# A change to a kernel

A Trainium2 kernel in raw Bass. Each change is traced through the code before it is run; then its result is given, and at the end why.

## The inputs

From the reference program:

~~~python
D_MODEL = 2048
BATCH = 1
SEQ = 256
DEPTH = 2
N_MIXERS = 2
HEAD_DIM = 128
MIX_WIDTH = D_MODEL
N_MEM_HEADS = 4
N_MIX_HEADS = (MIX_WIDTH - N_MEM_HEADS * HEAD_DIM) // HEAD_DIM
N_KV_GROUPS = 2
HEADS_PER_GROUP = N_MIX_HEADS // N_KV_GROUPS
N_MEM = 256
Q_BLOCK = 128
CMP_LEN = 32
CMP_STRIDE = 16
CMP_HIDDEN = 2 * HEAD_DIM
SEL_BLOCK = 64
N_SEL = 16
WINDOW = 512
N_BRANCH = 3
D_FF = 5632
CONV_WIDTH = 3
ROPE_THETA = 10000.0
NORM_EPS = 1e-6
SB_COLS = 3 * N_MIX_HEADS * HEAD_DIM + N_MEM_HEADS * HEAD_DIM
NSA_COLS = (N_MIX_HEADS * HEAD_DIM + 6 * N_KV_GROUPS * HEAD_DIM
            + N_BRANCH * N_MIX_HEADS + N_MEM_HEADS * HEAD_DIM)
kernel_name = "hybrid_stickbreak_nsa_memory_convffn"
_drawn_inputs = setup_inputs
def setup_inputs(seed: int = 0) -> dict:
    key = jax.random.key(seed)
    ks = jax.random.split(key, 16)
    f32 = jnp.float32
    n_sb = len(range(0, DEPTH, N_MIXERS))
    n_nsa = len(range(1, DEPTH, N_MIXERS))
    def normal(k, shape, scale):
        return jax.random.normal(k, shape, f32) * scale
    positions = (jax.random.randint(ks[2], (BATCH, 1), 0, 4096, dtype=jnp.int32)
                 + jnp.arange(SEQ, dtype=jnp.int32)[None, :])
    return {
        "x": normal(ks[0], (BATCH, SEQ, D_MODEL), 1.0),
        "mem": normal(ks[1], (BATCH, N_MEM, D_MODEL), 1.0),
        "positions": positions,
        "norm_g": 1.0 + normal(ks[3], (DEPTH, 5, D_MODEL), 0.05),
        "w_in_sb": normal(ks[4], (n_sb, D_MODEL, SB_COLS), D_MODEL ** -0.5),
        "w_in_nsa": normal(ks[5], (n_nsa, D_MODEL, NSA_COLS), D_MODEL ** -0.5),
        "cmp_pe": normal(ks[6], (n_nsa, 2, CMP_LEN, HEAD_DIM), 0.1),
        "cmp_w1": normal(ks[7], (n_nsa, 2, CMP_LEN * HEAD_DIM, CMP_HIDDEN), (CMP_LEN * HEAD_DIM) ** -0.5),
        "cmp_w2": normal(ks[8], (n_nsa, 2, CMP_HIDDEN, HEAD_DIM), CMP_HIDDEN ** -0.5),
        "w_mem_kv": normal(ks[9], (DEPTH, D_MODEL, 2 * N_MEM_HEADS * HEAD_DIM), D_MODEL ** -0.5),
        "w_o": normal(ks[10], (DEPTH, MIX_WIDTH, D_MODEL), MIX_WIDTH ** -0.5),
        "w_ffn_gate": normal(ks[11], (DEPTH, D_MODEL, D_FF), D_MODEL ** -0.5),
        "w_ffn_up": normal(ks[12], (DEPTH, D_MODEL, D_FF), D_MODEL ** -0.5),
        "ffn_conv_w": normal(ks[13], (DEPTH, CONV_WIDTH, D_FF), CONV_WIDTH ** -0.5),
        "ffn_conv_b": normal(ks[14], (DEPTH, D_FF), 0.01),
        "w_ffn_down": normal(ks[15], (DEPTH, D_FF, D_MODEL), D_FF ** -0.5),
    }
def setup_inputs(seed=0):
    import zlib
    import numpy as np
    out = dict(_drawn_inputs(seed))
    spreads = {}
    factors = {'ffn_conv_b': 7.036}
    for name, (base, spread) in spreads.items():
        noise = np.random.default_rng([zlib.crc32(name.encode()), seed]).standard_normal(out[name].shape)
        drawn = base * np.exp(spread * noise) if base else spread * noise
        out[name] = __import__('jax').numpy.asarray(drawn.astype(out[name].dtype))
    for name, factor in factors.items():
        out[name] = (out[name] * factor).astype(out[name].dtype)
    return out
~~~

## The kernel

This version passes the check below. Parts that the changes do not touch are left out, as marked.

~~~python
import itertools
from contextlib import ExitStack
import numpy as np
import concourse.bass as bass
from concourse import mybir
F32 = mybir.dt.float32
F32R = mybir.dt.float32r
BF16 = mybir.dt.bfloat16
I32 = mybir.dt.int32
ACT = mybir.ActivationFunctionType
ALU = mybir.AluOpType
AX_X = mybir.AxisListType.X
P = 128
T = 256
D = 2048
DT = D // P
DFF = 5632
FT = DFF // P
W = 512
# ... lines 20 to 27 left out
RING = 4
# ... lines 29 to 32 left out
TWO_PI_PARTS = (6.28125, 1.93500518798828125e-3, 3.01991598e-7)
C_IDENT, C_NEGL, C_NEGONES, C_FREQ = 0, P, 2 * P, 3 * P
# ... lines 35 to 41 stand in the diff
class Chunk:
    def __init__(self, name, w, ci, x, banks, kts=range(0, DT, 2), kind="wide", gate=None):
        self.name, self.w, self.ci, self.x, self.banks = name, w, ci, x, banks
        self.kts, self.kind, self.gate = list(kts), kind, gate
        self.ticks = []
    @property
    def last(self):
        return self.ticks[-1]
class Plan:
# ... lines 51 to 54 left out
    def chunk(self, *a, **k):
        c = Chunk(*a, **k)
        self.chunks[c.name] = c
        return c
# ... lines 59 to 61 left out
    def run(self, c):
        for p in range(len(c.kts)):
            self.put(c, p)
    def at(self, name, p=-1, off=0):
        return self.chunks[name].ticks[p] + off
    def do(self, tick, step, *args, on):
        for e in on.split():
            self.steps[e].setdefault(tick, []).append((step, args))
def schedule():
# ... lines 71 to 80 left out
    def projection(l):
        order = [12, 14, 0, 2, 4, 6, 8, 10]
        cs = [s.chunk(f"o{l}{c}", f"out{l}", c, "o", (0, 1) if c % 2 == 0 else (2, 3),
                      kts=order if c < 2 else range(0, DT, 2), gate=("o", l) if c < 2 else None) for c in range(4)]
        for p in range(8):
            s.put(cs[0], p)
            s.put(cs[1], p)
# ... lines 88 to 98 stand in the diff
    s.run(s.chunks["mem1k"])
    s.run(s.chunks["mem1v"])
    s.run(s.chunk("kcvc", "in1", 0, "h", (0, 1), gate=("h", 2)))
# ... lines 102 to 116 left out
    cs = [s.chunk(f"o1{c}", "out1", c, "o", (2, 3) if c % 2 == 0 else (0, 1),
                  kts=order if c < 2 else range(0, DT, 2), gate=("o", 1) if c < 2 else None) for c in range(4)]
# ... lines 119 to 124 left out
    at, do = s.at, s.do
    def stage(name, turn, dest, banks=(6, 7), rope=0, scale="h", apart=1):
# ... lines 127 to 138 left out
    def keep(name, dest, scale="h"):
# ... lines 140 to 142 left out
    def post(k, names, feeds):
        last = at(names[3])
# ... lines 145 to 148 left out
        if not feeds:
            for t in range(2):
                do(last, "last_tile", t, on="act dve")
# ... lines 152 to 174 stand in the diff
    for q in range(4):
        do(4 * q - 1, "mem_square", q, on="act dve")
    do(13, "msum", on="pe act dve")
# ... lines 178 to 183 left out
    for t in range(2):
        do(18 + 2 * t, "load_x", t, on="sp")
# ... lines 186 to 191 stand in the diff
    for i in range(3):
        stage(f"q{i}", at(f"k{i}", 2), f"q{i}")
# ... lines 194 to 278 left out
PLAN = schedule()
def build(nc, A):
    with ExitStack() as ctx:
        def sb(name, shape, dt=F32, stack=ctx):
            return stack.enter_context(nc.sbuf_tensor(name, shape, dt))
        def sem(name):
            return ctx.enter_context(nc.semaphore(name))
# ... lines 286 to 293 left out
        _, y = region([("h_front", [P, DT, T], F32), ("y", [P, 4, 2, W], F32)])
# ... lines 295 to 297 left out
        hi = [sb(f"hi{k}", [P, 2 * W], F32R) for k in range(RING)]
        lo = [sb(f"lo{k}", [P, 2 * W], F32R) for k in range(RING)]
# ... lines 300 to 305 left out
        cv = sb("cv", [P, 2, W])
        mf = sb("mf", [P, 2, W])
        cst = sb("cst", [P, C_COLS])
        msk = sb("msk", [P, M_COLS], BF16)
        gains = sb("gains", [P, 2, 3, DT])
        ss, xs = sb("ss", [P, 2, 4]), sb("xs", [P, 2, 4])
        tot, xtot, root, rpost, rx, rxp, rmem, nrx = (sb(n, [P, 2]) for n in (
            "tot", "xtot", "root", "rpost", "rx", "rxp", "rmem", "nrx"))
        mxs, nb, sums, guard, rs, wgt = (sb(n, [P, 8]) for n in ("mxs", "nb", "sums", "guard", "rs", "wgt"))
        neg = sb("neg", [P, 2 * P], F32R)
        pos, posf = sb("pos", [P, 2], I32), sb("posf", [P, 2])
        sb("line", [P, 88])
        mid, = region([("mid", [P, FT, 2, T], F32R)])
        _, taps = region([("mid_front", [P, FT - 4, 2, T], F32R), ("taps", [P, 4, W], F32)])
        o, q4, k4 = region([("o", [P, DT, 2, T], F32R), ("q4", [P, 2, 4, T], F32), ("k4", [P, 2, 4, T], F32)])
        _, _, kT, kc, vc = region([
            ("o_a", [P, DT, 2, T], F32R), ("q4_a", [P, 2, 4, T], F32), ("kT", [P, GROUPS, 2, T + 16], F32),
            ("kc", [P, GROUPS, T], F32), ("vc", [P, GROUPS, T], F32)])
# ... lines 324 to 328 left out
        (amem, memT, _, km, vm, qm, pm, ptm, v4, ab, rl, sph, spl, aw, row0) = region(
            [("amem", [P, DT, 2, T], F32R), ("memT", [P, DT, T], F32), *common, ("v4", [P, 2, 2, W], F32),
             ("ab", [P, 384], F32), ("rl", [P, 384], F32), ("sph", [P, 384], F32R), ("spl", [P, 384], F32R), ("aw", [P, 384], F32),
             ("row0", [P, D], F32)])
# ... lines 333 to 348 left out
        B = [ctx.enter_context(nc.psum_tensor(f"bank{b}", [P, W], F32)) for b in range(8)]
        landed = [sem(f"landed{k}") for k in range(RING)]
        hi_done, lo_done, piece_done = sem("hi_done"), sem("lo_done"), sem("piece_done")
        staged, roped = sem("staged"), sem("roped")
        turned, copied, kept = sem("turned"), sem("copied"), sem("kept")
        xturned, xhi_done, h_done = sem("xturned"), sem("xhi_done"), sem("h_done")
        mhi_done, mlo_done = sem("mhi_done"), sem("mlo_done")
        msq_act, msq_done, msum_done, mroot_done, rmem_done = (sem(n) for n in (
# ... lines 357 to 368 stand in the diff
        z_ready, abs_ready, ln_ready, sp_ready, c_ready, a_ready = (sem(n) for n in (
            "z_ready", "abs_ready", "ln_ready", "sp_ready", "c_ready", "a_ready"))
        neg_done = sem("neg_done")
        pv_ready, ho_done = sem("pv_ready"), sem("ho_done")
        ns_ready, nb0_ready, nb1_ready, ne0_ready, ne1_ready, np_ready, nt_ready, npt_act, npt_dve = (sem(n) for n in (
            "ns_ready", "nb0_ready", "nb1_ready", "ne0_ready", "ne1_ready", "np_ready", "nt_ready", "npt_act", "npt_dve"))
        gt_done, gtT_done, gexp_done, g_done = sem("gt_done"), sem("gtT_done"), sem("gexp_done"), sem("g_done")
        win_done, blkhi_done, blk_done = sem("win_done"), sem("blkhi_done"), sem("blk_done")
        hid_evac, hidT_done, hexp_done, hs_done = sem("hid_evac"), sem("hidT_done"), sem("hexp_done"), sem("hs_done")
        cmpm_done, cmp_done, pad_done = sem("cmpm_done"), sem("cmp_done"), sem("pad_done")
        ang_done, sin_done, cos_done, trig_done = sem("ang_done"), sem("sin_done"), sem("cos_done"), sem("trig_done")
# ... lines 380 to 383 left out
        first_whi, first_wlo, first_mhi, first_mlo = (sem(n) for n in ("first_whi", "first_wlo", "first_mhi", "first_mlo"))
        s_row, s_l1, s_out = sem("s_row"), sem("s_l1"), sem("s_out")
        act_step, dve_step, pool_step = sem("act_step"), sem("dve_step"), sem("pool_step")
        ident = cst[:, C_IDENT:C_IDENT + P]
# ... lines 388 to 392 left out
        L1_LOADS = 16 * 3
# ... lines 394 to 399 stand in the diff
        PARTS = {k: sum(v[3] for v in PLAN.staged[:k + 1]) for k in ROPED}
        COPIED = [k for k, v in enumerate(PLAN.staged) if v[2] != "ffn"]
# ... lines 402 to 414 left out
        def half(t):
# ... lines 416 to 429 stand in the diff
        @block.sync
        def _(sp_):
            def load(n):
                c, p = PLAN.pieces[n]
                k = n % RING
                if n == 0:
                    sp_.dma_start(raw[0][:, 0:W], kv_piece(c, p)[:, 0:W]).then_inc(s_first, 16)
                    sp_.dma_start(memT[:, 0:1, :], A["memT"][:, 0:1, :]).then_inc(s_first_mem, 16)
                    sp_.dma_start(raw[0][:, W:2 * W], kv_piece(c, p)[:, W:2 * W]).then_inc(landed[0], 16)
# ... lines 439 to 491 left out
        def _(pe_):
            mm, tr = nc.tensor.matmul, nc.tensor.transpose
            bank_read = {}
            def take(b, by, value):
                if b in bank_read:
                    pe_.wait_ge(*bank_read[b])
                bank_read[b] = (by, value)
            def add(out, lhsT, rhs, first=False, last=True):
                return mm(out, lhsT, rhs, start=first, stop=last, skip_group_check=True)
            where_staged = {v[0]: k for k, v in enumerate(PLAN.staged)}
            where_kept = {v[0]: k for k, v in enumerate(PLAN.direct)}
            def take_banks(c):
                for t, b in enumerate(c.banks):
                    if c.name in where_staged:
                        take(b, staged, 2 * where_staged[c.name] + t + 1)
                    elif c.name in where_kept:
                        take(b, kept, 2 * where_kept[c.name] + t + 1)
                    else:
                        n = 4 * (2 * int(c.name[1]) + (c.name[0] == "d")) + int(c.name[2])
                        take(b, y_sq if t and c.name not in ("o03", "o13") else y_gain, 2 * n + 2)
            def wide(c, p, n):
# ... lines 513 to 517 left out
                    pe_.wait_ge(first_mlo, 1)
# ... lines 519 to 525 stand in the diff
                    pe_.wait_ge(mo_done, MEM_HEADS * c.gate[1] + kt0 - HEADS + 2)
                k, u = n % RING, operand[c.x]
                for q in range(2):
                    w_hi, w_lo = (w[k][:, q * W:(q + 1) * W] for w in (hi, lo))
                    first, last = p == 0 and q == 0, p == len(c.kts) - 1 and q == 1
                    if c.gate and c.gate[0] == "o" and kt0 < HEADS:
                        pe_.wait_ge(ho_done, HEADS * c.gate[1] + kt0 + q + 1)
                    if (n, q) == (0, 1):
                        pe_.wait_ge(lo_done, 1)
                        pe_.wait_ge(mlo_done, 1)
                    for t in range(2):
                        out, kt = B[c.banks[t]][:, :], kt0 + q
# ... lines 538 to 541 left out
            def apart(c, p, n):
                u = operand[c.x]
                def tile(t, n, p):
                    k = n % RING
                    for q in range(2):
                        w_hi, w_lo = (w[k][:, q * W:(q + 1) * W] for w in (hi, lo))
                        out, kt = B[c.banks[t]][:, :], c.kts[p] + q
# ... lines 549 to 552 left out
                if n == c.ticks[-RING]:
                    for i in range(RING):
                        pe_.wait_ge(lo_done, n + i + 1)
# ... lines 556 to 573 stand in the diff
                take(b, gt_done, 1)
# ... lines 575 to 591 left out
            def msum():
                take(4, mroot_done, 1)
                pe_.wait_ge(s_small, SMALL)
                pe_.wait_ge(msq_done, 5)
# ... lines 596 to 610 stand in the diff
                if rope:
# ... lines 612 to 614 left out
                for i, b in enumerate(banks):
                    take(b, copied, 2 * COPIED.index(k) + i + 1)
                    for q in range(2):
                        for t in range(2):
                            at = (2 * i + q) * P
# ... lines 620 to 634 stand in the diff
                l, k = divmod(g, MEM_HEADS)
                take(4, me_ready, 2 * g + 2)
# ... lines 637 to 640 left out
            def memB(g):
# ... lines 642 to 647 left out
            def memC(g):
# ... lines 649 to 655 left out
            def stickA(hd):
                s, k = hd // 4 % 2, hd % 4
                S = B[4]
# ... lines 659 to 665 left out
            def stickB(hd):
                S = B[4]
# ... lines 668 to 740 left out
            def nsaC(hd):
# ... lines 742 to 752 left out
                add(O[:, 0:T], v1[:, 0, vw], ptw[:, 0:T], False, False)
# ... lines 754 to 760 stand in the diff
            for _ in range(5):
                add(B[7][:, 0:T], st[:, 0, 0, 0:P], st[:, 0, 0, 0:T], True)
            for n, (c, p) in enumerate(PLAN.pieces):
                if n:
# ... lines 765 to 772 stand in the diff
                    does[step](*args)
        @block.scalar
        def _(act_):
            act = nc.scalar.activation
            done = [0]
            def finish(ins):
                ins.then_inc(act_step, 1)
                done[0] += 1
                act_.wait_ge(act_step, done[0])
            act_.dma_start(gains[:], A["gains"]).then_inc(s_gains, 16)
# ... lines 783 to 807 left out
            def feed_mem(l, j):
# ... lines 809 to 814 left out
                for q in range(2):
                    kt = 2 * j + q
                    m = act(amem[:, kt, 0, :], quarters[l][j // 2][:, kt % 4, :], ACT.Copy,
                            scale=gains[:, l, 2, kt:kt + 1])
                m.then_inc(mhi_done, 1)
            def mem_square(q):
# ... lines 821 to 824 left out
            def msum():
# ... lines 826 to 828 left out
                act(root[:], B[4][:, 0:4].rearrange("p (t o) -> p t o", o=2)[:, :, 0], ACT.Sqrt, bias=col(C_EPS),
                    scale=1.0 / D).then_inc(mroot_done, 1)
            def feed_x(j):
                act_.wait_ge(s_xt[j // 2], 16)
                for q in range(2):
                    kt = 2 * j + q
                    m = act(h[:, kt, 0, :], xT[:, kt, 1, :], ACT.Copy, scale=gains[:, 0, 0, kt:kt + 1])
                m.then_inc(xhi_done, 1)
            def turnx(f, j):
# ... lines 838 to 852 stand in the diff
                        act_.wait_ge(s_x[t], 16)
                else:
                    act_.wait_ge(x_new, 8 * (f - 1) + 2 * c + 2)
# ... lines 856 to 860 left out
            def rx_root(f):
                act_.wait_ge(xtot_done, f + 1)
                act(root[:], xtot[:], ACT.Sqrt, bias=col(C_EPS), scale=1.0 / D).then_inc(root_x, 1)
            def evac(k):
                name, _, _, _, scale = PLAN.staged[k]
# ... lines 866 to 868 left out
                elif scale == "p":
                    act_.wait_ge(rxp_done, 2 * (FFN.index(k) // (2 * PAIRS)) + 2)
# ... lines 871 to 877 stand in the diff
                for t in range(2):
                    act(st[:, k % 2, t, :], B[c.banks[t]][:, :], ACT.Copy, scale=scale_of(scale)[:, t:t + 1])\
                        .then_inc(staged, 1)
            def keep(k):
                name, dest, scale = PLAN.direct[k]
# ... lines 883 to 885 left out
                    to = v4[:, int(dest[1]) % 2]
# ... lines 887 to 893 stand in the diff
                        .then_inc(kept, 1)
            def ychunk(k, i):
# ... lines 896 to 899 left out
                act_.wait_ge(piece_done, c.last + 1)
                act(mf[:, 0, :], B[c.banks[0]][:, :], ACT.Square, accum_out=ss[:, 0, i:i + 1]).then_inc(y_sq, 1)
                act_.wait_ge(y_gain, 2 * n + 1)
                act(mf[:, 1, :], B[c.banks[1]][:, :], ACT.Square, accum_out=ss[:, 1, i:i + 1]).then_inc(y_sq, 1)
# ... lines 904 to 997 left out
                m.then_inc(ne1_ready, 1)
# ... lines 999 to 1005 stand in the diff
                    "nsaA": nsaA, "nsaB": nsaB}
# ... lines 1007 to 1012 left out
        def _(dve):
            tt, ts, stt = nc.vector.tensor_tensor, nc.vector.tensor_scalar, nc.vector.scalar_tensor_tensor
            copy = nc.vector.tensor_copy
            count = [0]
            def finish(ins):
                ins.then_inc(dve_step, 1)
                count[0] += 1
                dve.wait_ge(dve_step, count[0])
# ... lines 1021 to 1048 left out
            def feed_mem(l, j):
# ... lines 1050 to 1052 left out
                for q in range(2):
                    kt = 2 * j + q
# ... lines 1055 to 1057 left out
            def mem_square(q):
# ... lines 1059 to 1061 left out
                if q == 3:
                    for i, n in enumerate((2 * T, T)):
                        dve.wait_ge(msq_done, 3 + i)
                        tt(msq[:, 0, 0:n], msq[:, 0, 0:n], msq[:, 0, n:2 * n], ALU.add).then_inc(msq_done, 1)
            def msum():
                dve.wait_ge(mroot_done, 1)
                nc.vector.reciprocal(rmem[:], root[:]).then_inc(rmem_done, 1)
            def feed_x(j):
                dve.wait_ge(xhi_done, j + 1)
                for q in range(2):
                    kt = 2 * j + q
                    m = stt(h[:, kt, 1, :], xT[:, kt, 1, :], gains[:, 0, 0, kt:kt + 1], h[:, kt, 0, :].bitcast(F32),
                            ALU.mult, ALU.subtract)
# ... lines 1075 to 1100 stand in the diff
                    dve.wait_ge(turned, 2 * ON_PE.index(k) + i + 1)
                    two = slice(2 * i, 2 * i + 2)
# ... lines 1103 to 1109 left out
                    copy(to, B[b][:].rearrange("p (q t) -> p q t", q=2)).then_inc(copied, 1)
            def blocks(k, r):
# ... lines 1112 to 1149 left out
            def post(k):
# ... lines 1151 to 1153 left out
                nc.vector.reciprocal(rpost[:], root[:]).then_inc(rpost_done, 1)
            def last_norm(k, t):
                n = NORMS[k] + t + 1
                dve.wait_ge(y_sq, 8 * k + 7 + t)
                nc.vector.reduce_sum(tot[:, t:t + 1], ss[:, t, :], AX_X).then_inc(tot_done, 1)
# ... lines 1159 to 1161 left out
                nc.vector.reciprocal(rpost[:, t:t + 1], root[:, t:t + 1]).then_inc(rpost_done, 1)
                dve.wait_ge(rpost_done, n)
# ... lines 1164 to 1179 stand in the diff
                    at = x[:, t, c * W:(c + 1) * W]
# ... lines 1181 to 1187 stand in the diff
                    dve.wait_ge(rpost_done, NORMS[k + 1])
                    for j in range(2):
                        part = slice(j * T, (j + 1) * T)
                        for t in range(2):
                            m = stt(x[:, t, part], y[:, 0, t, part], rpost[:, t:t + 1], x[:, t, part], ALU.mult, ALU.add)
# ... lines 1193 to 1199 stand in the diff
                dve.wait_ge(ms_ready, g + 1)
                finish(nc.vector.reduce_max(mxs[:, 0:2], B[4][:].rearrange("p (t m) -> p t m", t=2), AX_X))
                ts(nb[:, 0:2], mxs[:, 0:2], -SCALE, None, ALU.mult).then_inc(mb_ready, 1)
            def memS(g):
                dve.wait_ge(me_ready, 2 * g + 2)
                finish(nc.vector.reciprocal(rs[:, 0:2], sums[:, 0:2]))
                for t in range(2):
# ... lines 1207 to 1214 stand in the diff
            def stickA(hd):
                dve.wait_ge(abs_ready, hd + 1)
# ... lines 1217 to 1220 left out
                tt(spl[:], rl[:], sph[:].bitcast(F32), ALU.subtract).then_inc(sp_ready, 1)
# ... lines 1222 to 1224 left out
            def conv(n, part):
# ... lines 1226 to 1249 left out
                elif part == 4:
                    tt(later, later, row[0], ALU.mult).then_inc(conv_step, 1)
                else:
                    after(7)
                    tt(cv[:], cv[:], later, ALU.add).then_inc(conv_done, 1)
            def gateup(n):
                k = FFN[2 * n + 1]
                for t in range(2):
                    dve.wait_ge(silu_done, 2 * n + t + 1)
                    dve.wait_ge(staged, 2 * k + t + 1)
                    tt(mf[:, t, :], st[:, k % 2, t, :], cv[:, t, :], ALU.mult).then_inc(mf_done, 1)
# ... lines 1261 to 1267 stand in the diff
                if r == 3:
                    m.then_inc(mturned, 1)
            def midlo(n):
                l, i = divmod(n, PAIRS)
                for b in range(2):
                    dve.wait_ge(midhi_done, 2 * n + b + 1)
                    kt = 4 * i + 2 * b
# ... lines 1275 to 1284 stand in the diff
                parts = eg[:].rearrange("p t (h b) -> p t h b", b=3)
                nc.vector.reciprocal(G[:, :, 0:2].rearrange("p h t -> p t h"), parts[:, :, :, 0])
# ... lines 1287 to 1340 left out
            def nsaB(hd):
                dve.wait_ge(nt_ready, 2 * hd + 2)
                copy(ptw[:], B[7][:, :]).then_inc(npt_dve, 1)
# ... lines 1344 to 1350 stand in the diff
            for n in range(-LEAD, TICKS):
                if n + LEAD < TICKS:
# ... lines 1353 to 1356 left out
        def _(pool):
            tt, ts = nc.gpsimd.tensor_tensor, nc.gpsimd.tensor_scalar
            count = [0]
            def finish(ins):
                ins.then_inc(pool_step, 1)
                count[0] += 1
                pool.wait_ge(pool_step, count[0])
# ... lines 1364 to 1382 left out
            does = {"angles": angles}
# ... lines 1384 to 1386 left out
def kernel(x, mem, positions, norm_g, w_in_sb, w_in_nsa, cmp_pe, cmp_w1, cmp_w2, w_mem_kv, w_o,
# ... lines 1388 to 1390 left out
    from concourse.bass_utils import run_bass_kernel_spmd as run
# ... lines 1392 to 1399 stand in the diff
    consts[:, C_NEGONES:C_NEGONES + P] = -1
# ... lines 1401 to 1408 stand in the diff
    masks[:, M_IDENT:M_IDENT + P] = np.eye(P)
    masks[:, M_STICK:M_STICK + P] = NEG * np.tril(np.ones((P, P)))
# ... lines 1411 to 1420 left out
    arrays = {"in0": wide(np.concatenate(
# ... lines 1422 to 1438 left out
    gains = np.asarray(norm_g)
# ... lines 1440 to 1442 left out
    arrays["taps"] = np.broadcast_to(taps.reshape(2, 4, PAIRS, W).transpose(0, 2, 1, 3)[:, :, None], (2, PAIRS, P, 4, W))
    arrays["zeros"] = np.zeros((1, 2, W), np.float32)
# ... lines 1445 to 1451 stand in the diff
    arrays = {n: np.ascontiguousarray(a) for n, a in arrays.items()}
    A = {n: nc.dram_tensor("in_" + n, a.shape, mybir.dt.from_np(a.dtype), kind="ExternalInput").ap()
         for n, a in arrays.items()}
# ... lines 1455 to 1458 stand in the diff
~~~

## The check

Each version is built for the chip and then run in the instruction-level simulator with its race detector on. The run must end, and the outputs must be finite and agree with the reference within bounds. A version can fail by a data race, a semaphore race, a deadlock, NaN or inf, wrong values, a read of memory that it has not written, or a refusal by the build. The simulator fills memory that was never written with NaN and refuses most reads of bytes that still belong to an earlier tile.

## Change 1, to the kernel above

~~~diff
--- before.py
+++ after.py
@@ -35,7 +35,8 @@
 C_SEL = 3 * P + P // 2
 C_ONES, C_EPS, C_HALFPI = (C_SEL + 2 * NC + k for k in (0, 2, 3))
 C_PERM = C_SEL + 2 * NC + 4
-C_COLS = C_PERM + 2 * P
+C_PAR = C_PERM + 2 * P
+C_COLS = C_PAR + 4
 M_IDENT, M_STICK, M_CAUSAL, M_CMP = 0, P, 2 * P, 3 * P
 M_COLS = 3 * P + 2 * CMP_STRIDE
 BY_BLOCKS = ["mem0k", "qm0"] + [f"{n}{i}" for i in range(3) for n in "qk"]
@@ -88,11 +89,12 @@
         s.run(cs[2])
         s.run(cs[3])
     def ffn(l):
+        banks = [(0, 1), (2, 3)] if l == 0 else [(2, 3), (0, 1)]
         for i in range(PAIRS):
-            s.run(s.chunk(f"g{l}.{i}", f"gate{l}", i, "h", (0, 1), gate=("h", 1 + 2 * l) if i == 0 else None))
-            s.run(s.chunk(f"u{l}.{i}", f"up{l}", i, "h", (2, 3)))
+            s.run(s.chunk(f"g{l}.{i}", f"gate{l}", i, "h", banks[0], gate=("h", 1 + 2 * l) if i == 0 else None))
+            s.run(s.chunk(f"u{l}.{i}", f"up{l}", i, "h", banks[1]))
         for c in range(4):
-            s.run(s.chunk(f"d{l}{c}", f"down{l}", c, "mid", (0, 1) if c % 2 == 0 else (2, 3), kts=range(0, FT, 2),
+            s.run(s.chunk(f"d{l}{c}", f"down{l}", c, "mid", banks[c % 2], kts=range(0, FT, 2),
                           gate=("mid", l) if c == 0 else None))
     projection(0)
     ffn(0)
@@ -152,23 +154,32 @@
             return
         if k == 1:
             do(last, "post", k, on="act dve")
+            for c, late in enumerate((0, 0, 1, 2)):
+                if c:
+                    do(last + late, "xscale", k, c, on="act")
+                do(last + late, "xadd", k, c, on="dve")
+                for j in (2 * c, 2 * c + 1):
+                    do(last + feeds[j], "turnx", k + 1, j, on="pe act dve")
         else:
             do(last - 3, "tile", k, 0, on="act dve")
-            do(last, "tile", k, 1, on="act dve")
-        late = [0, 0, 1, 2]
-        for c in range(4):
-            if c:
-                do(last + late[c], "xscale", k, c, on="act")
-            if c or k == 1:
-                do(last + late[c], "xadd", k, c, on="dve")
-            if c == 0 and k % 2 == 0:
-                do(last, "keep_busy", 16, on="pe")
-            for j in (2 * c, 2 * c + 1):
-                do(last + feeds[j], "turnx", k + 1, j, on="pe act dve")
+            do(last - 2, "turn_first", k + 1, 0, on="pe act dve")
+            do(last - 1, "tile", k, 1, on="act dve")
+            do(last - 1, "second_add", k, 0, on="dve")
+            do(last - 1, "turn_first", k + 1, 1, on="dve")
+            do(last, "turn_first", k + 1, 1, on="act")
+            do(last - 1, "second_add", k, 1, on="dve")
+            do(last, "turnx", k + 1, 2, on="act dve")
+            do(last + 1, "last_gains", k, on="dve")
+            for c in (2, 3):
+                do(last + c - 1, "xscale", k, c, on="act")
+                do(last + c - 1, "xadd", k, c, on="dve")
+                for j in (2 * c - 1, 2 * c):
+                    do(last + feeds[j], "turnx", k + 1, j, on="pe act dve")
+            do(last + feeds[7], "turnx", k + 1, 7, on="pe act dve")
         for c in range(4):
             do(last + feeds[7] - 3 + c, "xsq", k + 1, c, on="act")
         do(last + feeds[7] + 1, "rx", k + 1, on="act dve")
-        if k % 2 == 0:
+        if k == 1:
             do(last + feeds[7] + 3, "rxturn", k + 1, on="pe dve")
     for j in range(8):
         do(2 * j - 3, "feed_mem", 0, j, on="act dve")
@@ -186,6 +197,7 @@
     for c in range(4):
         do(at("qm0", c + 2), "xsq", 0, c, on="act")
     do(at("qm0", 6), "rx", 0, on="act dve")
+    do(at("qm0", 7), "rxturn", 0, on="pe dve")
     stage("mem0k", at("qm0", 3), "km", scale="m")
     keep("mem0v", "vm", scale="m")
     stage("qm0", at("q0", 1), "qm")
@@ -357,12 +369,11 @@
             "msq_act", "msq_done", "msum_done", "mroot_done", "rmem_done"))
         y_sq, y_gain, root_y, rpost_done = sem("y_sq"), sem("y_gain"), sem("root_y"), sem("rpost_done")
         tile0_done, idle_set = sem("tile0_done"), sem("idle_set")
-        xhi_first, h_first = sem("xhi_first"), sem("h_first")
         tot_done, y_scaled, x_new = sem("tot_done"), sem("y_scaled"), sem("x_new")
         x_sq, xtot_done, root_x, rx_done = sem("x_sq"), sem("xtot_done"), sem("root_x"), sem("rx_done")
         conv_step, conv_done, silu_done, mf_done = sem("conv_step"), sem("conv_done"), sem("silu_done"), sem("mf_done")
         s_taps, s_shift, mturned = sem("s_taps"), sem("s_shift"), sem("mturned")
-        rxp_ready, rxp_done = sem("rxp_ready"), sem("rxp_done")
+        rxt_ready, rxp_done = sem("rxt_ready"), sem("rxp_done")
         midhi_done, mid_done = sem("midhi_done"), sem("mid_done")
         ms_ready, mb_ready, me_ready, mp_ready, mt_ready, mpt_ready, mv_ready, mo_done = (sem(n) for n in (
             "ms_ready", "mb_ready", "me_ready", "mp_ready", "mt_ready", "mpt_ready", "mv_ready", "mo_done"))
@@ -394,6 +405,7 @@
         TICKS = len(PLAN.pieces)
         APART = {t: name for name in ("o03", "o13", "d13") for t in PLAN.chunks[name].ticks[-RING:]}
         NORMS = [0, 2, 3, 5, 7]
+        SCALED = [0, 4, 10, 14]
         LAST_ORDER = [(0, 1, 2, 3), (3, 0, 1, 2)]
         FEED_GAIN = [(0, 0), (0, 2), (1, 0), (1, 2)]
         ROPED = [k for k, v in enumerate(PLAN.staged) if v[3]]
@@ -416,14 +428,16 @@
             return slice(t * P, (t + 1) * P)
         def scale_of(scale):
             return {"m": rmem, "h": rx, "p": rxp}[scale]
-        def fed_from(f, j, q):
-            if f % 2 and j < 2:
-                return (6 + q, 0) if j == 0 else (5, q * T)
-            return 6 + j % 2, q * T
-        def by_parity(f, a):
-            return a.rearrange("p (m j) -> p j m", j=2) if f % 2 else a
-        def ordered(f, a):
-            return a.rearrange("p (j m) -> p j m", j=2) if f % 2 else a
+        FED_BEFORE = [0, 8, 18, 26]
+        FIRST_BANK = (6, 4)
+        def fed(f, j, t=0):
+            return FED_BEFORE[f] + (j + 1 if f % 2 == 0 else 2 * t + j + 1 if j < 2 else j + 3)
+        def by_parity(a):
+            return a.rearrange("p (m j) -> p j m", j=2)
+        def token_order(f, a):
+            return a if f % 2 else by_parity(a)
+        def parity_order(f, a):
+            return a if f % 2 else a.rearrange("p (j m) -> p j m", j=2)
         def feed_of(c):
             return 1 + (c.last >= PLAN.at("g0.0")) + (c.last >= PLAN.at("kcvc")) + (c.last >= PLAN.at("g1.0"))
         block = ctx.enter_context(nc.Block())
@@ -519,7 +533,7 @@
                 elif c.gate and c.gate[0] == "m":
                     pe_.wait_ge(mlo_done, 8 * c.gate[1] + p + 1)
                 elif c.gate and c.gate[0] == "h":
-                    pe_.wait_ge(h_done, 8 * c.gate[1] + p + 1)
+                    pe_.wait_ge(h_done, fed(c.gate[1], p))
                 elif c.gate and c.gate[0] == "mid":
                     pe_.wait_ge(mid_done, FT // 2 * c.gate[1] + p + 1)
                 elif c.gate and kt0 >= HEADS:
@@ -556,18 +570,36 @@
                         m = tile(0, n + i, p + i)
                     m.then_inc(tile0_done, 1)
                 tile(1, n, p).then_inc(piece_done, 1)
-            def first_feed(c, n):
-                take_banks(c)
-                f, k = c.gate[1], n % RING
-                for q in range(2):
-                    w_hi, w_lo = (w[k][:, q * W:(q + 1) * W] for w in (hi, lo))
-                    pe_.wait_ge(*((xhi_done, 8 * f + 1) if q else (xhi_first, f // 2 + 1)))
-                    for t in range(2):
-                        add(B[c.banks[t]][:, :], h[:, q, 0, half(t)], w_hi, q == 0, False)
-                        add(B[c.banks[t]][:, :], h[:, q, 0, half(t)], w_lo, False, False)
-                    pe_.wait_ge(*((h_done, 8 * f + 1) if q else (h_first, f // 2 + 1)))
-                    for t in range(2):
-                        m = add(B[c.banks[t]][:, :], h[:, q, 1, half(t)], w_hi, False, False)
+            def first_feed(c, p, n):
+                f = c.gate[1]
+                def rounded(t, p, n):
+                    k = n % RING
+                    for q in range(2):
+                        u = h[:, 2 * p + q, 0, half(t)]
+                        add(B[c.banks[t]][:, :], u, hi[k][:, q * W:(q + 1) * W], p == 0 and q == 0, False)
+                        add(B[c.banks[t]][:, :], u, lo[k][:, q * W:(q + 1) * W], False, False)
+                def rest(t, p, n):
+                    k = n % RING
+                    for q in range(2):
+                        m = add(B[c.banks[t]][:, :], h[:, 2 * p + q, 1, half(t)], hi[k][:, q * W:(q + 1) * W], False, False)
+                    return m
+                if p == 0:
+                    take_banks(c)
+                    for i in range(2):
+                        pe_.wait_ge(lo_done, n + i + 1)
+                        pe_.wait_ge(h_done, fed(f, i, 0))
+                        rounded(0, i, n + i)
+                        rest(0, i, n + i)
+                    turn_first(f, 1)
+                tiles = (1,) if p < 2 else (0, 1)
+                pe_.wait_ge(xhi_done, fed(f, p, 1))
+                for t in tiles:
+                    rounded(t, p, n)
+                if p == 1:
+                    turnx(f, 2)
+                pe_.wait_ge(h_done, fed(f, p, 1))
+                for t in tiles:
+                    m = rest(t, p, n)
                 m.then_inc(piece_done, 1)
             def gates(c, p, n):
                 b, k = c.banks[0], n % RING
@@ -596,15 +628,23 @@
                 for t in range(2):
                     m = add(B[4][:, 2 * t:2 * t + 2], msq[:, 0, half(t)], cst[:, C_ONES:C_ONES + 2], t == 0)
                 m.then_inc(msum_done, 1)
+            def turn_first(f, t):
+                pe_.wait_ge(x_new, 8 * (f - 1) + t + 1)
+                for j in range(2):
+                    b = FIRST_BANK[t] + j
+                    take(b, h_done, fed(f, j, t))
+                    for q in range(2):
+                        kt = 2 * j + q
+                        m = tr(B[b][:, half(q)], x[:, t, kt * P:(kt + 1) * P], ident)
+                    m.then_inc(xturned, 1)
             def turnx(f, j):
                 pe_.wait_ge(x_new, 8 * (f - 1) + (j + 1 if j < 2 else j // 2 * 2 + 2))
-                for b in sorted({fed_from(f, j, q)[0] for q in range(2)}):
-                    take(b, h_done, 8 * f + j + 1)
+                b = 6 + j % 2
+                take(b, h_done, fed(f, j))
                 for q in range(2):
-                    b, at = fed_from(f, j, q)
                     for t in range(2):
                         kt = 2 * j + q
-                        m = tr(B[b][:, at + t * P:at + (t + 1) * P], x[:, t, kt * P:(kt + 1) * P], ident)
+                        m = tr(B[b][:, q * T + t * P:q * T + (t + 1) * P], x[:, t, kt * P:(kt + 1) * P], ident)
                 m.then_inc(xturned, 1)
             def turn(k):
                 name, banks, dest, rope, _ = PLAN.staged[k]
@@ -620,15 +660,11 @@
                             m = tr(B[b][:, q * T + t * P:q * T + (t + 1) * P], st[:, k % 2, t, at:at + P], ident)
                     m.then_inc(turned, 1)
             def rxturn(f):
-                take(5, rxp_done, f + 1)
-                pe_.wait_ge(rx_done, f + 1)
-                for j in range(2):
-                    m = add(B[5][:, 2 * j:2 * j + 2], cst[:, C_PERM + j * P:C_PERM + (j + 1) * P], rx[:, :], j == 0)
-                m.then_inc(rxp_ready, 1)
-            def keep_busy(count):
-                pe_.wait_ge(*bank_read[4])
-                for _ in range(count):
-                    add(B[4][:, 0:2 * P], neg[:, 0:P], neg[:, :], True)
+                take(5, rx_done, f // 2 + 1)
+                pe_.wait_ge(rxp_done, f + 1)
+                for t in range(2):
+                    m = add(B[5][:, 2 * t:2 * t + 2], cst[:, C_PERM + t * P:C_PERM + (t + 1) * P], rxp[:, :], t == 0)
+                m.then_inc(rxt_ready, 1)
             def copied_at(name):
                 return 2 * COPIED.index(where_staged[name]) + 2
             def memA(g):
@@ -754,7 +790,7 @@
                 add(O[:, P:T], v1[:, 1, vs], ptw[:, T:T + P], False, False)
                 add(O[:, P:T], v1[:, 1, vw], ptw[:, T + P:2 * T], False).then_inc(pv_ready, 1)
             kinds = {"wide": wide, "gates": gates, "cmp": compress}
-            does = {"msum": msum, "turnx": turnx, "turn": turn, "keep_busy": keep_busy, "rxturn": rxturn, "memA": memA, "memB": memB, "memC": memC,
+            does = {"msum": msum, "turnx": turnx, "turn_first": turn_first, "turn": turn, "rxturn": rxturn, "memA": memA, "memB": memB, "memC": memC,
                     "stickA": stickA, "stickB": stickB, "stickC": stickC, "gatesT": gatesT, "hidT": hidT, "cmp": cmp,
                     "nsaA": nsaA, "nsaB": nsaB, "nsaC": nsaC}
             pe_.wait_ge(idle_set, 1)
@@ -765,8 +801,8 @@
                     pe_.wait_ge(lo_done, n + 1)
                 if n in APART:
                     apart(c, p, n)
-                elif c.gate in (("h", 1), ("h", 3)) and p == 0:
-                    first_feed(c, n)
+                elif c.gate in (("h", 1), ("h", 3)) and p < 3:
+                    first_feed(c, p, n)
                 else:
                     kinds[c.kind](c, p, n)
                 for step, args in steps("pe", n):
@@ -838,15 +874,21 @@
                 l, g = FEED_GAIN[f]
                 if f == 2:
                     act_.wait_ge(mlo_done, 16)
-                act_.wait_ge(xturned, 8 * (f - 1) + j + 1)
+                act_.wait_ge(xturned, fed(f, j) - 8)
                 for q in range(2):
                     kt = 2 * j + q
-                    b, c0 = fed_from(f, j, q)
-                    m = act(ordered(f, h[:, kt, 0, :]), by_parity(f, B[b][:, c0:c0 + T]), ACT.Copy,
+                    m = act(token_order(f, h[:, kt, 0, :]), parity_order(f, B[6 + j % 2][:, q * T:(q + 1) * T]), ACT.Copy,
                             scale=gains[:, l, g // 2, kt:kt + 1])
-                    if f % 2 and kt == 0:
-                        m.then_inc(xhi_first, 1)
                 m.then_inc(xhi_done, 1)
+            def turn_first(f, t):
+                l, g = FEED_GAIN[f]
+                for j in range(2):
+                    act_.wait_ge(xturned, fed(f, j, t) - 8)
+                    for q in range(2):
+                        kt = 2 * j + q
+                        m = act(h[:, kt, 0, half(t)], B[FIRST_BANK[t] + j][:, half(q)], ACT.Copy,
+                                scale=gains[:, l, g // 2, kt:kt + 1])
+                    m.then_inc(xhi_done, 1)
             def xsq(f, c):
                 if f == 0:
                     for t in range(2):
@@ -871,7 +913,7 @@
                     if FFN.index(k) % 2:
                         act_.wait_ge(conv_done, FFN.index(k) // 2 + 1)
                 else:
-                    act_.wait_ge(rx_done, feed_of(c))
+                    act_.wait_ge(rx_done, feed_of(c) // 2 + 1)
                 act_.wait_ge(piece_done, c.last + 1)
                 if k >= 2 and PLAN.staged[k - 2][0] in BY_BLOCKS:
                     act_.wait_ge(copied, 2 * COPIED.index(k - 2) + 2)
@@ -887,7 +929,7 @@
                 if scale == "m":
                     act_.wait_ge(rmem_done, 1)
                 else:
-                    act_.wait_ge(rx_done, feed_of(c))
+                    act_.wait_ge(rx_done, feed_of(c) // 2 + 1)
                 act_.wait_ge(piece_done, c.last + 1)
                 for t in range(2):
                     act(to[:, t, :], B[c.banks[t]][:, :], ACT.Copy, scale=scale_of(scale)[:, t:t + 1])\
@@ -999,7 +1041,7 @@
             def nsaB(hd):
                 act_.wait_ge(nt_ready, 2 * hd + 1)
                 act(pts[:], B[6][:, :], ACT.Copy).then_inc(npt_act, 1)
-            does = {"feed_mem": feed_mem, "msum": msum, "feed_x": feed_x, "turnx": turnx, "mem_square": mem_square, "xsq": xsq, "xscale": xscale, "rx": rx_root, "evac": evac,
+            does = {"feed_mem": feed_mem, "msum": msum, "feed_x": feed_x, "turnx": turnx, "turn_first": turn_first, "mem_square": mem_square, "xsq": xsq, "xscale": xscale, "rx": rx_root, "evac": evac,
                     "keep": keep, "ychunk": ychunk, "warm": warm, "tile": tile, "last_tile": last_tile, "post": post, "memA": memA, "memB": memB,
                     "stickA": stickA, "stickB": stickB, "silu": silu, "midhi": midhi, "angles": angles,
                     "gates": gates, "gatesT": gatesT, "windows": windows, "hidden": hidden, "hidT": hidT,
@@ -1075,26 +1117,26 @@
                 m.then_inc(h_done, 1)
             def turnx(f, j):
                 l, g = FEED_GAIN[f]
+                dve.wait_ge(xhi_done, fed(f, j))
                 for q in range(2):
                     kt = 2 * j + q
-                    b, c0 = fed_from(f, j, q)
-                    if f % 2 and kt == 0:
-                        dve.wait_ge(xhi_first, f // 2 + 1)
-                    else:
-                        dve.wait_ge(xhi_done, 8 * f + j + 1)
-                    m = stt(ordered(f, h[:, kt, 1, :]), by_parity(f, B[b][:, c0:c0 + T]),
-                            gains[:, l, g // 2, kt:kt + 1], ordered(f, h[:, kt, 0, :].bitcast(F32)), ALU.mult, ALU.subtract)
-                    if f % 2 and kt == 0:
-                        m.then_inc(h_first, 1)
+                    m = stt(token_order(f, h[:, kt, 1, :]), parity_order(f, B[6 + j % 2][:, q * T:(q + 1) * T]),
+                            gains[:, l, g // 2, kt:kt + 1], token_order(f, h[:, kt, 0, :].bitcast(F32)), ALU.mult, ALU.subtract)
                 m.then_inc(h_done, 1)
+            def turn_first(f, t):
+                l, g = FEED_GAIN[f]
+                for j in range(2):
+                    dve.wait_ge(xhi_done, fed(f, j, t))
+                    for q in range(2):
+                        kt = 2 * j + q
+                        m = stt(h[:, kt, 1, half(t)], B[FIRST_BANK[t] + j][:, half(q)], gains[:, l, g // 2, kt:kt + 1],
+                                h[:, kt, 0, half(t)].bitcast(F32), ALU.mult, ALU.subtract)
+                    m.then_inc(h_done, 1)
             def rx_inverse(f):
                 dve.wait_ge(x_sq, 8 * (f + 1))
                 nc.vector.reduce_sum(xtot[:], xs[:], AX_X).then_inc(xtot_done, 1)
                 dve.wait_ge(root_x, f + 1)
-                nc.vector.reciprocal(rx[:], root[:]).then_inc(rx_done, 1)
-                if f == 2:
-                    dve.wait_ge(rx_done, f + 1)
-                    ts(nrx[:], rx[:], -1.0, None, ALU.mult).then_inc(g_done, 1)
+                nc.vector.reciprocal(rxp[:], root[:]).then_inc(rxp_done, 1)
             def turned_copy(k):
                 name, banks, dest, rope, _ = PLAN.staged[k]
                 for i, b in enumerate(banks):
@@ -1164,16 +1206,17 @@
             def last_gain(k, t):
                 c = PLAN.chunks[("o03", None, "o13", "d13")[k]]
                 tt(y[:, 3, t, :], B[c.banks[t]][:, :], rows[k][:, 3 * W:4 * W], ALU.mult).then_inc(y_gain, 1)
-            def first_add(k, t, j):
-                part = slice(j * T, (j + 1) * T)
-                return stt(x[:, t, part], y[:, 0, t, part], rpost[:, t:t + 1], x[:, t, part], ALU.mult, ALU.add)
+            def scaled_add(k, c, t):
+                at = x[:, t, c * W:(c + 1) * W]
+                stt(at, y[:, c, t, :], rpost[:, t:t + 1], at, ALU.mult, ALU.add).then_inc(x_new, 1)
             def tile(k, t):
                 last_norm(k, t)
-                for j in range(2):
-                    m = first_add(k, t, j)
-                    if t:
-                        m.then_inc(x_new, 1)
-                last_gain(k, t)
+                scaled_add(k, 0, t)
+            def second_add(k, t):
+                scaled_add(k, 1, t)
+            def last_gains(k):
+                for t in range(2):
+                    last_gain(k, t)
             def last_tile(t):
                 last_norm(3, t)
                 for c in LAST_ORDER[t]:
@@ -1181,7 +1224,7 @@
                     if c == 0 or (c == 3 and t):
                         stt(at, y[:, c, t, :], rpost[:, t:t + 1], at, ALU.mult, ALU.add).then_inc(x_new, 1)
                     else:
-                        dve.wait_ge(y_scaled, 18 + 3 * t + c)
+                        dve.wait_ge(y_scaled, SCALED[3] + 3 * t + c)
                         tt(at, at, y[:, c, t, :], ALU.add).then_inc(x_new, 1)
             def xadd(k, c):
                 if c == 0:
@@ -1193,7 +1236,7 @@
                         m.then_inc(x_new, 1)
                     return
                 for t in range(2):
-                    dve.wait_ge(y_scaled, 6 * k + 2 * (c - 1) + t + 1)
+                    dve.wait_ge(y_scaled, SCALED[k] + 2 * (c - 1 if k == 1 else c - 2) + t + 1)
                     at = x[:, t, c * W:(c + 1) * W]
                     tt(at, at, y[:, c, t, :], ALU.add).then_inc(x_new, 1)
             def memA(g):
@@ -1207,8 +1250,9 @@
                     m = ts(pm[:, t, :], pm[:, t, :], rs[:, t:t + 1], None, ALU.mult)
                 m.then_inc(mp_ready, 1)
             def split_out(k, src, by):
-                finish(ts(o[:, k, 0, :], src, 1.0, None, ALU.mult))
-                tt(o[:, k, 1, :], src, o[:, k, 0, :].bitcast(F32), ALU.subtract).then_inc(by, 1)
+                o_hi, o_lo = (o[:, k, i, :].rearrange("p (j m) -> p j m", j=2) for i in range(2))
+                finish(ts(o_hi, by_parity(src), 1.0, None, ALU.mult))
+                tt(o_lo, by_parity(src), o_hi.bitcast(F32), ALU.subtract).then_inc(by, 1)
             def memC(g):
                 dve.wait_ge(mv_ready, g + 1)
                 split_out(HEADS + g % MEM_HEADS, B[5][:, 0:T], mo_done)
@@ -1261,7 +1305,7 @@
             def turnmid(n, r):
                 dve.wait_ge(mf_done, 2 * n + 2)
                 made = mf[:].rearrange("p j (f b i) -> p j f b i", b=4, i=32)
-                turned_ = cv[:].rearrange("p a w -> p (a w)").rearrange("p (f m j) -> p j f m", f=4, j=2)
+                turned_ = cv[:].rearrange("p a w -> p (a w)").rearrange("p (f j m) -> p j f m", f=4, j=2)
                 for a in range(4):
                     m = nc.vector.transpose(turned_[32 * r:32 * r + 32, :, :, 32 * a:32 * a + 32],
                                             made[32 * a:32 * a + 32, :, :, r, :])
@@ -1275,10 +1319,12 @@
                     tt(mid[:, kt:kt + 2, 1, :], cv[:, b, :].rearrange("p (q t) -> p q t", q=2),
                        mid[:, kt:kt + 2, 0, :].bitcast(F32), ALU.subtract).then_inc(mid_done, 1)
             def rxturn(f):
-                dve.wait_ge(rxp_ready, f // 2 + 1)
-                for t in range(2):
-                    at = slice(t * P // 2, (t + 1) * P // 2)
-                    copy(rxp[at, :], B[5][at, 0:4].rearrange("p (j t) -> p j t", t=2)[:, :, t]).then_inc(rxp_done, 1)
+                dve.wait_ge(rxt_ready, f // 2 + 1)
+                finish(tt(wgt[:, 0:4], B[5][:, 0:4], cst[:, C_PAR:C_PAR + 4], ALU.mult))
+                nc.vector.reduce_sum(rx[:], wgt[:, 0:4].rearrange("p (t j) -> p t j", t=2), AX_X).then_inc(rx_done, 1)
+                if f == 2:
+                    dve.wait_ge(rx_done, 2)
+                    ts(nrx[:], rx[:], -1.0, None, ALU.mult).then_inc(g_done, 1)
             def gatesT():
                 dve.wait_ge(gexp_done, 2)
                 finish(ts(eg[:], eg[:], 1.0, None, ALU.add))
@@ -1344,7 +1390,7 @@
             def nsaC(hd):
                 dve.wait_ge(pv_ready, HEADS + hd + 1)
                 split_out(hd, B[4][:, 0:T], ho_done)
-            does = {"feed_mem": feed_mem, "msum": msum, "feed_x": feed_x, "turnx": turnx, "rx": rx_inverse, "turned": turned_copy, "blocks": blocks,
+            does = {"feed_mem": feed_mem, "msum": msum, "feed_x": feed_x, "turnx": turnx, "turn_first": turn_first, "second_add": second_add, "last_gains": last_gains, "rx": rx_inverse, "turned": turned_copy, "blocks": blocks,
                     "rope": rope, "ychunk": ychunk, "post": post, "xadd": xadd, "tile": tile, "last_tile": last_tile, "mem_square": mem_square, "memA": memA, "memS": memS, "memC": memC, "stickA": stickA,
                     "stickC": stickC, "conv": conv, "rxturn": rxturn, "turnmid": turnmid, "gateup": gateup, "midlo": midlo, "gatesT": gatesT,
                     "windows": windows, "hidT": hidT, "cmp": cmp, "pad": pad, "nsaA": nsaA, "nsaS": nsaS, "nsaB": nsaB, "nsaC": nsaC}
@@ -1392,8 +1438,6 @@
     def wide(w):
         k, n = w.shape
         return w.reshape(k // T, 2, P, n // W, W).transpose(3, 0, 2, 1, 4).reshape(n // W, k // T, P, 2 * W)
-    def token_major(a):
-        return np.asarray(a)[0].reshape(2, P, D).transpose(1, 0, 2)
     consts = np.zeros((P, C_COLS), np.float32)
     consts[:, C_IDENT:C_IDENT + P] = np.eye(P)
     consts[:, C_NEGL:C_NEGL + P] = -np.tril(np.ones((P, P)))
@@ -1401,8 +1445,10 @@
     consts[:, C_FREQ:C_FREQ + P // 2] = (10000.0 ** (-np.arange(0, P, 2) / P)).astype(np.float32)
     consts[0:4 * NC, C_SEL:C_SEL + 2 * NC] = np.concatenate([np.eye(2 * NC), np.eye(2 * NC)])
     consts[:, C_ONES:C_ONES + 2] = 1
-    for j in range(2):
-        consts[(2 * np.arange(P) + j) % P, C_PERM + j * P + np.arange(P)] = 1
+    for t in range(2):
+        consts[t * P // 2 + np.arange(P) // 2, C_PERM + t * P + np.arange(P)] = 1
+        for j in range(2):
+            consts[:, C_PAR + 2 * t + j] = np.arange(P) % 2 == j
     consts[:, C_EPS] = EPS
     consts[:, C_HALFPI] = np.pi / 2
     masks = np.zeros((P, M_COLS), np.float32)
@@ -1445,7 +1491,7 @@
     arrays["positions"] = np.asarray(positions)[0].reshape(2, P).T
     arrays["consts"] = consts
     arrays["masks"] = masks.astype(ml_dtypes.bfloat16)
-    arrays["x"] = token_major(x)
+    arrays["x"] = np.asarray(x)[0].reshape(P, 2, D)
     arrays["xT"] = np.asarray(x)[0].T.reshape(DT, P, T).transpose(1, 0, 2)
     arrays["memT"] = np.asarray(mem)[0].T.reshape(DT, P, T).transpose(1, 0, 2)
     nc = bacc.Bacc("TRN2", target_bir_lowering=False, num_devices=1)
@@ -1455,4 +1501,4 @@
     A["out"] = nc.dram_tensor("out", (P, 2, D), F32, kind="ExternalOutput").ap()
     build(nc, A)
     got = run(nc, [{"in_" + n: a for n, a in arrays.items()}], core_ids=[0]).results[0]["out"]
-    return np.ascontiguousarray(got.transpose(1, 0, 2)).reshape(1, T, D)
+    return np.ascontiguousarray(got).reshape(1, T, D)
~~~

### Trace

1. Hunks in order.
- Constants: `C_PAR` adds 4 columns to `cst` (16 bytes per partition).
- `ffn`: layer 1 swaps bank pairs, g on (2,3), u on (0,1).
- `post`: new tick order for k=0,2 with `turn_first`, `second_add` and `last_gains`; `keep_busy` goes; `rxturn` moves to k=1, plus one for feed 0.
- Semaphores: `xhi_first`, `h_first` and `rxp_ready` go; `rxt_ready` comes; `SCALED` is new.
- Helpers: `fed`, `FIRST_BANK=(6,4)`, `token_order`, `parity_order`.
- PE: `first_feed` covers p=0..2; `turn_first`, `turnx` and `rxturn` are rewritten.
- ACT: `turn_first`; `rx_done` thresholds become `feed_of(c) // 2 + 1`.
- DVE: feeds, `rx_inverse` writes `rxp`, `rxturn` writes `rx`; `split_out` and `turnmid` change layout.
- Host: `x` and `out` become reshape(P,2,D); `C_PERM` changes.

2. Does the token layout agree everywhere? `x[p,t]` now holds token 2p+t. Feed 0 uses `xT` and is in token order. `split_out` reads the source through `"p (m j) -> p j m"` and writes `"p (j m)"`, so o column 128j+m is token 2m+j. Projection bank t, partition m is then token 2m+t, as in `x`. Odd feeds copy transposes of `x[:, t]` unchanged: the parity order that the convolution already had. `turnmid` stores `(f j m)`, so the down projection also gives 2m+t. Feed 2 writes bank column 128j+m to h column 2m+j, token order for attention. `reshape(1, T, D)` restores tokens. Closed.

3. Is the norm scale permuted correctly? `consts[t * P // 2 + np.arange(P) // 2, C_PERM + ...]` makes bank 5 row m, columns 2t and 2t+1, equal to rxp[64t+m//2, 0:2]. For t=1, m=5 that is row 66 for token 133, and 133 = 2·66+1. `C_PAR` keeps j = m%2 = 1, and the sum over j gives rx[5,1]. The t=1 matmul has start false: the first one cleared the bits of the bank and set only columns 0:2, so columns 2:4 overwrite (the Trainium skill's PSUM page). The `tt` has one PSUM and one SBUF input, legal for the vector engine. `finish` separates the write of `wgt` from the reduction.

4. Feed counts. Feed 0 gives 8. Feed 1: `turn_first` t=0 gives 9,10; t=1 gives 11,12; j=2..7 give 13..18. `fed(1,2)` = 8+5 = 13 and `fed(1,7)` = 18. Feed 2 ends at 26, feed 3 at 36. `FED_BEFORE = [0, 8, 18, 26]` matches. `xturned` starts at feed 1, so `fed(...) - 8` is exact. Each increment has one engine as its source.

5. `x_new` for k=0: tile 0 →1, tile 1 →2, `second_add` →3,4, `xadd` 2 →6, `xadd` 3 →8. PE `turn_first` needs 1 and 2; `turnx` j=2,3 needs 4, j=4,5 needs 6, j=6,7 needs 8. k=1 keeps its 8. `y_scaled`: 4, 6, 4 give starts 0, 4, 10, 14; the last tile asks 14+3+1 = 18 for t=1, c=1, after three increments for t=0. Closed.

6. Can DVE block PE at the handover? Let L be the last tick of o03. DVE at L-1 runs `turn_first(1,1)` and waits for ACT's copy, which waits for PE's transpose inside `first_feed` p=0, at PE tick L+1. PE there needs `lo_done` up to L+3, that is piece L+2. DVE converts piece n+LEAD before the steps of n, so LEAD must be at least 3. The value is left out, but `apart` at PE tick L-3 waits for the lo part of piece L, while DVE `tile(k,0)` at L-3 needs PE's `tile0_done`; the passing code therefore already needs LEAD ≥ 3. Piece L+2 reuses the slot of L-2, finished by `tile(1, n, p)` without waiting on DVE. ACT tick L-1 has converted it too. The wait is met.

7. The next wait: ACT and DVE `turnx(1,2)` at tick L need PE `turnx(f, 2)` at p=1, tick L+2. PE needs `xhi_done` 12, `x_new` 4 (DVE at L-1) and `lo_done` L+3, all present. Its `h_done` wait for `rest` comes after the transpose. Is `turnx(1,3)` issued later on PE? It sits at `last + feeds[3]`; `feeds` is left out. A value of 2 or 3 keeps the order; 1 would put j=3 ahead of j=2. The printed lines do not settle this.

8. Accumulation in `first_feed`: p=0 does tile 0 for pieces n and n+1, then tile 1 for n; p=1 does only tile 1; p=2 does both. Each product appears once. The start flag is set once per bank. Piece n+1's slot is not freed until its own `piece_done`. Operands of tile 0 are in `half(0)`, written before `h_done` 9 and 10.

9. Banks. `turn_first` t=0 uses 6,7 and t=1 uses 4,5, each after `take`. `turnx` j=2 on bank 6 waits for `h_done` 9, which follows ACT's read and DVE's read. ACT and DVE read one bank in turn through `xhi_done`. o03 keeps (2,3) while g0.0 takes (0,1); o13 holds (0,1) while g1.0 takes (2,3). `last_gains` at L+1 precedes u0.0 at L+9, whose `take` waits `y_gain`. The square on ACT precedes the gain through `last_norm`'s `y_sq` wait, so no bank conflict there.

10. y after `h_front` overlays h from kt=8: y chunk c is h kt 8+2c and 9+2c. The j=4 feed overwrites y[:,0] after `x_new` 6, and j=7 overwrites y[:,3] after 8, with `xadd` 3 done. `last_gains` writes y[:,3] before `xadd(2)` in DVE order. Whether the row operand could be reloaded by L+1 lies in left-out load lines.

11. `rx_done` is now 1 for feed 0 and 2 for feed 2. `feed_of` 1→1, 3→2. FFN evacuations wait `rxp_done` 2 and 4, the values of `rx_inverse(1)` and `(3)`. At feed 0, DVE computes `rxp` at qm0 tick 6; PE and DVE turn it at tick 7, which can finish while ACT waits in qm0's evacuation. For feed 2 the turn is at `last + feeds[7] + 3`; if DVE's tick were beyond ACT's evacuation of kcvc, DVE's lo conversion would wait on ACT. The passing code met this bound for g0.0 with the same offset, which shows it for feeds 1 and 3 only; the list for k=1 is left out.

12. `rxp` rewrites: `rx_inverse(1)` follows DVE's wait on `rxt_ready` 1, so PE has read it. `rx` for feed 2 is written long after layer 0's evacuations through the o, y and x chain. PE reads `cst` after `s_small` in `msum`, and DVE inherits that through `rxt_ready`; how `cst` is loaded is left out.

13. Weighing: no printed line gives a fault. Remaining risks are the left-out `feeds`, a row reload before the delayed gain, and hidden thresholds on changed counts. The riskiest new access is PE's early use of piece n+1 with tile 0 in `first_feed`, closed by `pe_.wait_ge(lo_done, n + i + 1)` and `pe_.wait_ge(h_done, fed(f, i, 0))`. The forecast is a pass, with deadlock or a race as the alternatives.

Verdict before the run: it passes the check (chance of passing: 72 in 100).

### Result

The version passed the check. It also gave the right result on a Trainium2 chip.

## Why change 1 passed

A near version deadlocked:

~~~text
DeadlockException: Deadlock detected!
simulate(): machine quiescent with 23 timeline(s) still parked — deadlock:
  core 0 I-1209: parked on SemWait { wait: SyncWait { sync_type: semaphore, id: 105, ant_name: Some("lo_done"), wait_mode: sem_ge_imm, wait_value: Some(516), wait_reg: None }, receive_overhead_ns: 0 }
  core 0 I-15582: parked on SemWait { wait: SyncWait { sync_type: semaphore, id: 112, ant_name: Some("xturned"), wait_mode: sem_ge_imm, wait_value: Some(21), wait_reg: None }, receive_overhead_ns: 8 }
[cut]
~~~

From that version to this one:

~~~diff
--- before.py
+++ after.py
@@ -90,9 +90,10 @@
         s.run(cs[3])
     def ffn(l):
+        banks = [(0, 1), (2, 3)] if l == 0 else [(2, 3), (0, 1)]
         for i in range(PAIRS):
-            s.run(s.chunk(f"g{l}.{i}", f"gate{l}", i, "h", (0, 1), gate=("h", 1 + 2 * l) if i == 0 else None))
-            s.run(s.chunk(f"u{l}.{i}", f"up{l}", i, "h", (2, 3)))
+            s.run(s.chunk(f"g{l}.{i}", f"gate{l}", i, "h", banks[0], gate=("h", 1 + 2 * l) if i == 0 else None))
+            s.run(s.chunk(f"u{l}.{i}", f"up{l}", i, "h", banks[1]))
         for c in range(4):
-            s.run(s.chunk(f"d{l}{c}", f"down{l}", c, "mid", (0, 1) if c % 2 == 0 else (2, 3), kts=range(0, FT, 2),
+            s.run(s.chunk(f"d{l}{c}", f"down{l}", c, "mid", banks[c % 2], kts=range(0, FT, 2),
                           gate=("mid", l) if c == 0 else None))
     projection(0)
~~~

The tightest place is the handover from `o13` to `g1.0`. With L the last tick of `o13`, DVE enters `turn_first(3, 1)` at L-1 and waits for `xhi_done` 29 (26+2+0+1). ACT's copy for it waits for `xturned` 21 (29-8). PE makes that transpose only inside `first_feed` p=0, after `take_banks(c)`.

`o13` sits in banks (0, 1), and they are released by `y_gain` 24, since n = 4·2+3 = 11 and the value is 2n+2. That increment comes from `last_gains` at L+1, behind DVE's wait. `g1.0` must therefore not need those banks: `banks = [(0, 1), (2, 3)] if l == 0 else [(2, 3), (0, 1)]` gives it (2, 3), last held by `o12`. `u1.0`, eight ticks later, takes (0, 1).

The near version kept `g1.0` on (0, 1). The cycle is PE on `y_gain`, DVE on `xhi_done`, ACT on `xturned`. The message prints the last, value 21. The other two are likely, as the list is cut; `lo_done` 516 is likely a knock-on wait, since DVE no longer converts pieces. Layer 0 is safe either way: `o03` holds (2, 3) and `g0.0` takes (0, 1). The rule comes from the code: in-order engine programs with a circular wait.

The trace in hindsight. The forecast was right. 

Step 6 asked the right question, whether DVE blocks PE at the handover, but worked it for feed 1 only and weighed `lo_done`, not the `take_banks` wait for `y_gain`. Step 9 has the deciding fact, "o13 holds (0,1) while g1.0 takes (2,3)", yet uses it against bank conflicts, not the cycle. Step 13 therefore names a different riskiest place.

Steps 7, 10 and 12 rest partly on left-out lines; step 6's `LEAD` bound and step 11's offset argument are inferences from the passing code. The pass settles the doubts on `feeds`, the row reload and the late `rxturn` for this build in the simulator; the chip run gave the right result.

To carry over. When a release such as `last_gains` is moved behind a wait that PE must satisfy inside its next chunk, check for each layer that this chunk's `take_banks` does not need the banks that release frees.
